# A change to a kernel

A Trainium2 kernel in raw Bass. Each change is traced through the code before it is run; then its result is given, and at the end why.

## The inputs

From the reference program:

~~~python
D_MODEL = 1024
BATCH = 1
SEQ = 256
DEPTH = 1
HEAD_DIM = 128
HEADS_PER_GROUP = 4
ATTN_GROUPS = ((128, 1), (512, 4), (2048, 16))
N_ATTN_GROUPS = len(ATTN_GROUPS)
ATTN_HEADS = HEADS_PER_GROUP * N_ATTN_GROUPS
ATTN_QK_WIDTH = ATTN_HEADS * HEAD_DIM
ATTN_OUT_WIDTH = HEADS_PER_GROUP * HEAD_DIM
BLOCK = 128
ROPE_THETA = 500000.0
ROPE_DIM = HEAD_DIM // 4
SSM_WIDTH = 512
SSM_GROUP = 16
SSM_GROUPS = SSM_WIDTH // SSM_GROUP
SSM_STATE = 64
DT_MIN = 0.001
DT_MAX = 0.1
D_FF = -(-8 * D_MODEL // (3 * 256)) * 256
PLE_DIM = 256
EPS = 1e-6
IN_WIDTH = 3 * ATTN_QK_WIDTH + SSM_WIDTH + 2 * D_MODEL
DEPTH_2 = 2
GRID_W = 64
CTX_LEN = 256
N_MIXERS = 4
Q_BLOCK = 128
ROPE_THETA_2 = 10000.0
NORM_EPS = 1e-6
CONV_WIDTH = 31
CONV_PAD = CONV_WIDTH // 2
GQA_HEADS = 16
GQA_KV_HEADS = 4
GQA_GROUP = GQA_HEADS // GQA_KV_HEADS
GQA_HEAD_DIM = D_MODEL // GQA_HEADS
POOL_WINDOWS = (2, 4, 8, 16)
POOL_GROUP = D_MODEL // len(POOL_WINDOWS)
MLA_HEADS = 16
MLA_NOPE = 64
MLA_V = 64
def setup_inputs(seed=0):
    out = dict(first_inputs(seed))
    for name, value in second_inputs(seed + 1).items():
        if name != "x":
            out[name + "_2"] = value
    return out
def setup_inputs(seed=0):
    import zlib
    import numpy as np
    out = dict(_drawn_inputs(seed))
    spreads = {}
    factors = {'g_mix': 3.822,
     'a_re': 8.0,
     'a_im': 3.353,
     'log_dt': 3.443,
     'b_re': 4.783,
     'b_im': 4.719,
     'c_re': 4.659,
     'c_im': 4.687,
     'ctx_2': 4.027,
     'norm1_g_2': 5.177,
     'conv_b_dw_2': 8.0,
     'conv_ln_g_2': 5.015,
     'conv_ln_b_2': 8.0,
     'gqa_q_norm_2': 8.0,
     'gqa_k_norm_2': 8.0}
    for name, (base, spread) in spreads.items():
        noise = np.random.default_rng([zlib.crc32(name.encode()), seed]).standard_normal(out[name].shape)
        drawn = base * np.exp(spread * noise) if base else spread * noise
        out[name] = __import__('jax').numpy.asarray(drawn.astype(out[name].dtype))
    for name, factor in factors.items():
        out[name] = (out[name] * factor).astype(out[name].dtype)
    return out
~~~

## The kernel

This version passes the check below. Parts that the changes do not touch are left out, as marked.

~~~python
from contextlib import ExitStack
import numpy as np
import concourse.bass as bass
from concourse import mybir
ALU = mybir.AluOpType
ACT = mybir.ActivationFunctionType
F32 = mybir.dt.float32
F32R = mybir.dt.float32r
I32 = mybir.dt.int32
AX_X = mybir.AxisListType.X
P = 128
TR = 8
D = 1024
KD = D // P
T1 = 256
HD = 128
NHG = 4
# ... lines 18 to 36 left out
PHASES = [("in", 28), ("attnproj", 2), ("glu", 4), ("out", 4), ("ffn", 22), ("down", 11), ("ple", 5),
          ("pw1", 8), ("pw2", 4), ("ff1a", 16), ("ff2a", 16), ("qkv", 6), ("wo", 4), ("ff1b", 16), ("ff2b", 16)]
FIRST = {}
_b = 0
for _name, _n in PHASES:
    FIRST[_name] = _b
# ... lines 43 to 46 left out
MODS = 48
HALVES = 48
class Pos:
    def __init__(self, b, l, i=0):
        self.b, self.l, self.q, self.k, self.h = b + 4 * i, l + 4 * i, b // 4 + i, b % 4, l // 2 + 2 * i
        self.least = l
def each_block(eng, phase, body, roll=True):
    b0, n = FIRST[phase], COUNT[phase]
    l = 0
    while l < n:
        if roll and l >= 4 and (b0 + l) % 4 == 0 and n - l >= 8:
            quads = (n - l - 1) // 4
            with eng.Fori(0, quads) as i:
                for k in range(4):
                    body(Pos(b0 + l + k, l + k, i))
            l += 4 * quads
# ... lines 63 to 76 stand in the diff
CW = sum(w for _, w in CONSTS)
def program(nc, I, out):
    ctx = ExitStack()
    with ctx:
        def sb(name, shape, dt=F32):
            return ctx.enter_context(nc.sbuf_tensor(name, shape, dt))
        def sem(name):
            return ctx.enter_context(nc.semaphore(name))
# ... lines 85 to 89 left out
        X = sb("X", [P, 2, KD, T1])
        cst = sb("cst", [P, CW])
        C = {}
# ... lines 93 to 97 left out
        rstd = sb("rstd", [P, 512])
# ... lines 99 to 101 left out
        scc = sb("scc", [P, 46])
        stat = sb("stat", [P, 64])
        A = sb("A", [P, 22016])
        def area(start, n):
            return A[:, start:start + n]
# ... lines 107 to 143 left out
        hid1 = area(0, DFF // P * T1)
        sg1 = area(6144, 1024).rearrange("p (r w) -> p r w", r=2)
        tg1 = area(7168, 1024).rearrange("p (r w) -> p r w", r=2)
        pin = area(8192, 512)
# ... lines 148 to 166 stand in the diff
        gtab = area(17408, 512).rearrange("p (s t) -> p s t", s=2)
        gt1 = area(4608, 1024).rearrange("p (r w) -> p r w", r=2)
# ... lines 169 to 172 left out
        pb = [ctx.enter_context(nc.psum_tensor(f"bank{n}", [P, 512], F32)) for n in range(8)]
        landed = [sem(f"raw_landed{n}") for n in range(RAW)]
        whi_ready = sem("whi_ready")
        wlo_ready = sem("wlo_ready")
        block_done = sem("block_done")
# ... lines 178 to 184 stand in the diff
        mod_ready = sem("mod_ready")
        x_landed = sem("x_landed")
        cst_landed = sem("cst_landed")
        ssm_landed = sem("ssm_landed")
        mask_landed = sem("mask_landed")
# ... lines 190 to 196 stand in the diff
        ctx_summed = sem("ctx_summed")
        ctx_std = sem("ctx_std")
# ... lines 199 to 204 left out
        nlo_ready = sem("nlo_ready")
        evac = {name: sem("evac_" + name) for name, _ in PHASES}
# ... lines 207 to 242 left out
        sig_ready = sem("sig_ready")
# ... lines 244 to 250 left out
        xlo_ready = sem("x_lo_ready")
        plep_ready = sem("plep_ready")
# ... lines 253 to 264 stand in the diff
        cen_ready = sem("centred_ready")
        vsq_ready = sem("var_sq_ready")
        vsum_done = sem("var_sum_done")
        lstd_ready = sem("ln_std_ready")
        lnx_ready = sem("ln_scaled_ready")
        lns_ready = sem("ln_silu_ready")
        lny_ready = sem("ln_silu_product_ready")
        lnhi_ready = sem("ln_hi_ready")
# ... lines 273 to 279 stand in the diff
        gq_n = sem("gq_normed")
        gq_rot = sem("gq_rotated")
# ... lines 282 to 321 left out
        def _(sync):
            def load(phase, p):
                if p.least >= 4 or FIRST[phase] >= 4:
                    sync.wait_ge(wlo_ready, p.b - 3)
                src = source(phase, p)
                dst = raw[:, p.k, :].rearrange("p (c m) -> p c m", c=src.shape[1])
                sync.dma_start(dst, src).then_inc(landed[p.k], 16)
            def load_mod(layer, t):
                ring_, landed_ = (modraw1, modraw1_landed) if layer else (modraw, modraw_landed)
                n = len(landed_)
# ... lines 332 to 339 stand in the diff
                    for l in range(28):
                        load(name, Pos(l, l))
                        if l == 1:
                            sync.dma_start(crw, I["ct"]).then_inc(ssm_landed, 16)
                            sync.dma_start(bl, I["bl"]).then_inc(ssm_landed, 16)
                        if 4 <= l:
                            load_mod(0, 2 * (l - 4))
                            load_mod(0, 2 * (l - 4) + 1)
                        if l == 4:
                            sync.dma_start(msk[:, 0:1152], I["masks"]).then_inc(mask_landed, 16)
                    continue
                if name == "out":
                    sync.wait_ge(s_used, TR)
                    sync.wait_ge(roped, 12)
                    sync.wait_ge(y_done, NTILE)
                    sync.dma_start(X[:, 1, :, :], I["ctx"]).then_inc(ctx_landed, 16)
# ... lines 356 to 376 stand in the diff
            sync.wait_ge(out_stored, 64)
        NU = [4, 4, 4, 8, 8, 8, 4]
# ... lines 379 to 382 left out
        SUM_BANK = [7, 0, 0, 2, 7, 7, 7]
# ... lines 384 to 401 left out
        def sums(pe, r):
            for u in range(NSQ[r]):
                pe.wait_ge(sq_ready, SQBASE[r] + u + 1)
                s = flat(SQ_AT[r], u)
                if NSQ[r] == 4:
                    mm = sum_pair(pe, pb[SUM_BANK[r]][:, 0:256], s, u)
                else:
                    mm = pe.matmul(pb[SUM_BANK[r]][:, :], C["ones"], s, start=(u == 0), stop=(u == 7))
                mm.then_inc(sq_used, 1)
        def std(act, r):
            w = 256 if NSQ[r] == 4 else 512
            act.wait_ge(sq_used, SQBASE[r + 1])
            act.activation(rstd[:, 0:w], pb[SUM_BANK[r]][:, 0:w], ACT.Sqrt, scale=1.0 / D, bias=epsb).then_inc(std_ready, 1)
        def hi_parts(act, r):
            for u in range(NU[r]):
                act.wait_ge(n_ready, NBASE[r] + u + 1)
                act.activation(ahi[:, 512 * u:512 * u + 512], flat(NB_AT[r], u), ACT.Copy).then_inc(nhi_ready, 1)
        def lo_parts(pool, r):
            for u in range(NU[r]):
                pool.wait_ge(nhi_ready, NBASE[r] - 4 * (r > 2) + u + 1)
                pool.tensor_tensor(alo[:, 512 * u:512 * u + 512], flat(NB_AT[r], u),
                                   ahi[:, 512 * u:512 * u + 512].bitcast(F32), ALU.subtract).then_inc(nlo_ready, 1)
        def wait_norm(pe, r, kc=None):
# ... lines 425 to 430 stand in the diff
        ROT_BANK = [0, 1, 0, 5, 4, 7]
        def units_of(l):
            return [e for e in range(6) if UNIT_BLOCK[e] == l]
        @block.scalar
        def _(act):
            chain = [0]
            def link(ins):
                chain[0] += 1
                ins.then_inc(ach, 1)
                act.wait_ge(ach, chain[0])
            def hi(p_b, q, k):
# ... lines 442 to 444 left out
                act.activation(whi[:, k % 2, :], raw[:, kk, :], ACT.Copy).then_inc(whi_ready, 1)
# ... lines 446 to 449 left out
            act.dma_start(cst[:, :], I["consts"]).then_inc(cst_landed, 16)
            act.dma_start(posw[:, 0, :].bitcast(I32), I["pos"]).then_inc(pos_landed, 16)
# ... lines 452 to 490 left out
            def attention_out(n):
                c0 = 2048 + 256 * (n // 2) + 128 * (n % 2)
                act.wait_ge(o_done, n + 1)
                act.activation(ahi[:, c0:c0 + 128], pb[6][:, 0:128], ACT.Copy).then_inc(ohi_ready, 1)
# ... lines 495 to 505 left out
            def yhi(c):
                act.wait_ge(gelu_ready, c + 1)
                act.activation(ahi[:, 3072 + 256 * c:3328 + 256 * c], u_s[:, c, :], ACT.Copy).then_inc(yhi_ready, 1)
            def mod_rows(layer, m):
                n = 6 * layer + m
# ... lines 511 to 518 stand in the diff
                    mod_rows(0, (l - 6) // 4)
                attention_early(l - GATE0)
                ahead(p)
                bank = pb[l % 2][:, :].rearrange("p (a t) -> p a t", a=2)
                act.wait_ge(block_done, p.b + 1)
                if l < Q0:
                    act.activation(u_s[:, 2 * l:2 * l + 2, :], bank, ACT.Copy).then_inc(evac["in"], 1)
                    if l == 1:
                        rotary_sines()
                elif l < K0:
                    act.activation(q_s[:, 2 * (l - Q0):2 * (l - Q0) + 2, :], bank, ACT.Copy).then_inc(evac["in"], 1)
                elif l < V0:
                    act.activation(k_s[:, 2 * (l - K0):2 * (l - K0) + 2, :], bank, ACT.Copy).then_inc(evac["in"], 1)
                elif l < GATE0:
                    if l == V0:
                        act.wait_ge(ct_ready, 1)
                    act.activation(v_s[:, :, 256 * (l - V0):256 * (l - V0) + 256], bank, ACT.Copy)\
                       .then_inc(evac["in"], 1)
# ... lines 537 to 615 left out
            for l in range(5):
# ... lines 617 to 623 left out
                else:
                    act.activation(area(8704 + 512 * (l - 1), 512), pb[3 + l][:, :], ACT.Sigmoid).then_inc(sig_ready, 1)
# ... lines 626 to 630 left out
            squares(act, 2, lambda u: [(evac["ple"], u + 1)])
            std(act, 2)
            last_ahead("ple")
            act.wait_ge(ctx_summed, 4)
            act.activation(rstd[:, 256:512], pb[1][:, 256:512], ACT.Sqrt, scale=1.0 / D, bias=epsb)\
# ... lines 636 to 674 stand in the diff
                    for m in range(2):
# ... lines 676 to 694 stand in the diff
                    act.wait_ge(vsum_done, u - 3)
# ... lines 696 to 702 stand in the diff
                   .then_inc(lns_ready, 1)
                if u >= 1:
                    v = u - 1
                    act.wait_ge(lny_ready, v + 1)
                    act.activation(ahi[:, 512 * v:512 * v + 512], cacc[:, v, :, :].rearrange("p s t -> p (s t)"),
                                   ACT.Copy).then_inc(lnhi_ready, 1)
            act.wait_ge(lny_ready, KD)
            act.activation(ahi[:, 512 * 7:4096], cacc[:, 7, :, :].rearrange("p s t -> p (s t)"),
                           ACT.Copy).then_inc(lnhi_ready, 1)
# ... lines 712 to 715 left out
            def relus(p):
# ... lines 717 to 719 left out
                for m in range(1 if one else 2):
                    if one:
                        n, w = p.l, 32 + p.l
                        par, src = (p.least % 2), pb[p.k]
                        first = p.least < 2
                    else:
                        n, w = p.l * 2 + m, p.l * 2 + m
                        par, src = m, pb[2 * p.k + m]
# ... lines 728 to 766 left out
            def head_std(e):
                n = UNITS[e]
                act.wait_ge(gq_ms, e + 1)
                act.activation(gsq[:, 512 * n:512 * n + 512], pb[MS_BANK[e]][:, :], ACT.Sqrt, scale=1.0 / 64,
                               bias=epsb).then_inc(gq_std, 1)
# ... lines 772 to 831 left out
        def _(dve):
            chain = [0]
            def link(ins):
                chain[0] += 1
                ins.then_inc(dch, 1)
                dve.wait_ge(dch, chain[0])
# ... lines 838 to 1126 left out
                    dve.tensor_tensor(xu, xu, s.rearrange("p (a t) -> p a t", a=2), ALU.add).then_inc(evac["ple"], 1)
# ... lines 1128 to 1133 left out
            def norm_mod(r, layer, shift, g):
# ... lines 1135 to 1138 left out
                for u in range(NU[r]):
                    nb = ring(NB_AT[r], u)
                    if u >= 4:
                        dve.wait_ge(nlo_ready, nb0 + u - 3)
# ... lines 1143 to 1147 left out
                    else:
                        link(dve.tensor_tensor(nb, X[:, 0, 2 * u:2 * u + 2, :],
                                               rstd[:, 0:256].unsqueeze(1).broadcast_to([P, 2, T1]), ALU.mult))
                        for a in range(2):
                            c = 2 * u + a
                            i = dve.tensor_scalar(nb[:, a, :], nb[:, a, :], amul[:, c, 0:1],
                                                  mods[:, layer, 8 * shift + c, 0:1], ALU.mult, ALU.add)
                    i.then_inc(n_ready, 1)
            last_ahead("ple")
            dve.wait_ge(ctx_std, 1)
# ... lines 1158 to 1195 stand in the diff
            dve.wait_ge(lstd_ready, 1)
            link(dve.reciprocal(rstd[:, :], rstd[:, :]))
            for u in range(KD):
                cu = cacc[:, u, :, :].rearrange("p s t -> p (s t)")
                link(dve.tensor_tensor(cu, cu, rstd[:, :], ALU.mult))
                dve.tensor_scalar(cu, cu, C["lng"][:, u:u + 1], C["lnb"][:, u:u + 1], ALU.mult, ALU.add)\
                   .then_inc(lnx_ready, 1)
                if u >= 1:
# ... lines 1204 to 1206 left out
                    dve.tensor_tensor(cv, cv, csq[:, v % 4, :], ALU.mult).then_inc(lny_ready, 1)
            cv = cacc[:, 7, :, :].rearrange("p s t -> p (s t)")
            dve.wait_ge(lns_ready, 8)
            dve.tensor_tensor(cv, cv, csq[:, 3, :], ALU.mult).then_inc(lny_ready, 1)
# ... lines 1211 to 1246 left out
            def head_rotate(e):
                n = UNITS[e]
                x = area(512 * n, 512)
                if n < 4:
                    part = x.rearrange("p (a t) -> p a t", a=2)
# ... lines 1252 to 1254 left out
                else:
                    part, rot = x[:, 0:256], pb[ROT_BANK[e]][:, 0:256]
# ... lines 1257 to 1320 left out
        def _(pool):
            chain = [0]
            def link(ins):
                chain[0] += 1
                ins.then_inc(pch, 1)
                pool.wait_ge(pch, chain[0])
# ... lines 1327 to 1382 left out
            for n in range(8):
                pool.wait_ge(evac["in"], GATE0 + n + 1)
# ... lines 1385 to 1394 left out
            hidden_lo(0, 0, 11, 512, hid1, 2048)
            pool.wait_ge(phi_ready, 1)
# ... lines 1397 to 1416 stand in the diff
                                   ahi[:, 512 * u:512 * u + 512].bitcast(F32), ALU.subtract).then_inc(lnlo_ready, 1)
            lo_parts(pool, 4)
# ... lines 1419 to 1442 left out
        def _(pe):
# ... lines 1444 to 1450 left out
            def feature_block(p, kn, outs, at, t, chunk_wait=None, free=False):
                pe.wait_ge(wlo_ready, p.b + 1)
                (wh, wl), w = tiles(p, kn)
                ms = range(w // P)
                for c, m in ([(c, m) for c in range(kn) for m in ms] if (chunk_wait or free) and t == 512 else
                             [(c, m) for m in ms for c in range(kn)]):
                    if chunk_wait and m == 0:
                        chunk_wait(c)
                    mm = three(outs(m), wh[:, c, P * m:P * m + P], wl[:, c, P * m:P * m + P],
                               ahi[:, at + t * c:at + t * c + t], alo[:, at + t * c:at + t * c + t],
                               c == 0, c == kn - 1)
                    if free and m == ms[-1] and c in (1, 3):
                        mm.then_inc(chunks_free, 1)
                mm.then_inc(block_done, 1)
            def token_block(p, t, na):
                pe.wait_ge(wlo_ready, p.b + 1)
                (wh, wl), _ = tiles(p, KD)
                for a in range(na):
                    for c in range(KD):
                        x0 = t * c + P * a
                        bank = pb[(p.l % 2 if na == 2 else 2 + a // 2)]
                        mm = three(bank[:, 256 * (a % 2):256 * (a % 2) + 256], ahi[:, x0:x0 + P], alo[:, x0:x0 + P],
                                   wh[:, c, :], wl[:, c, :], c == 0, c == KD - 1)
                mm.then_inc(block_done, 1)
            def row_block(p, at, t, last, bank0=0, tile_wait=None):
# ... lines 1476 to 1479 left out
                for c, m in ([(c, m) for m in range(8) for c in range(2)] if last else
# ... lines 1481 to 1484 left out
                    mm = three(o_, wh[:, c, P * m:P * m + P], wl[:, c, P * m:P * m + P],
                               ahi[:, s + t * c:s + t * c + t], alo[:, s + t * c:s + t * c + t],
                               p.least == 0 and c == 0 and m % per == 0, last and c == 1,
                               skip_group_check=True)
# ... lines 1489 to 1507 stand in the diff
                pick = C["ident"].rearrange("p (g w) -> p g w", g=4)[:, :, 0:2]
                for n in range(2):
                    x0 = 256 + 16 * m + 8 * n
                    mm = pe.matmul(pb[7][:, x0:x0 + 8], modrow[layer][:, m % 2, P * n:P * n + P], pick,
                                   start=True, stop=True)
                mm.then_inc(mod_turned, 1)
            pe.wait_ge(cst_landed, 16)
            sums(pe, 0)
            def ssm_bu(j):
                r = 32 * (j % 4)
                if j == 0:
                    pe.wait_ge(ssm_landed, 32)
                    pe.wait_ge(evac["in"], 2)
                if j >= 2:
                    pe.wait_ge(bu_used, j - 1)
                for s in range(2):
                    mm = pe.matmul(half(2 + 2 * (j % 2), s), bl[r:r + 32, j // 4, s, :], u_s[r:r + 32, j // 4, :],
                                   start=True, stop=True)
                mm.then_inc(bu_done, 1)
            def ssm_y(j):
# ... lines 1528 to 1533 left out
                for s in range(2):
                    mm = pe.matmul(pb[6][r:r + 32, 256 * (c % 2):256 * (c % 2) + 256], ct[:, s, j, :],
# ... lines 1536 to 1544 left out
            def scores(n):
# ... lines 1546 to 1550 left out
                for kt in range(1 + qt):
                    for g in range(NG):
                        mm = pe.matmul(pb[4 + kt][:, P * g:P * g + P], q_s[:, NHG * g + h, P * qt:P * qt + P],
                                       k_s[:, NHG * g + h, P * kt:P * kt + P], start=True, stop=True)
                mm.then_inc(s_done, 1)
            def turn_probs(n):
# ... lines 1557 to 1559 left out
                for kt in range(1 + n % 2):
                    for g in range(NG):
                        x0 = 384 * kt + P * g
                        mm = pe.transpose(pb[2 + kt][:, P * g:P * g + P], pr[:, n % 2, x0:x0 + P], C["ident"])
                mm.then_inc(pt_done, 1)
            def weigh(n):
# ... lines 1566 to 1572 left out
                for kt in range(1 + qt):
                    for g in range(NG):
                        mm = pe.matmul(pb[6][:, 0:128], v_s[:, kt, P * (NHG * g + h):P * (NHG * g + h) + P],
# ... lines 1576 to 1626 left out
            def pe_ffn(p):
                if p.least >= 4:
                    pe.wait_ge(evac["ffn"], 2 * p.h - 2)
                feature_block(p, KD, lambda m: half(p.k, m), 0, T1,
                              (lambda c: wait_norm(pe, 1, c)) if p.least == 0 else None)
# ... lines 1632 to 1636 left out
            for l in range(5):
# ... lines 1638 to 1640 left out
                else:
                    feature_block(p, KD, lambda m: half(3 + l, m), 0, T1,
# ... lines 1643 to 1647 left out
                        sum_pair(pe, pb[1][:, 256:512], flat(SQ_AT[3], u), u).then_inc(ctx_summed, 1)
# ... lines 1649 to 1660 stand in the diff
                    t = pieces.pop(0)
                    most -= 1
# ... lines 1663 to 1692 stand in the diff
                p = Pos(FIRST["pw2"] + l, l)
# ... lines 1694 to 1698 left out
                feature_block(p, KD, lambda m: pb[2 * p.k + m][:, :], 0, 512,
                              (lambda c: pe.wait_ge(lnlo_ready, c + 1)) if l == 0 else None)
            pe.wait_ge(evac["pw2"], 8)
            sums(pe, 4)
            def pe_ff1(p, one, r):
                if p.least >= 4:
                    pe.wait_ge(relu_ready, 32 + p.l - 3 if one else 2 * p.l - 6)
                feature_block(p, KD, (lambda m: half(p.k, m)) if one else (lambda m: pb[2 * p.k + m][:, :]), 0,
                              T1 if one else 512, (lambda c: wait_norm(pe, r, c)) if p.least == 0 else None,
                              not one and p.least == 15)
            each_block(pe, "ff1a", lambda p: pe_ff1(p, False, 4))
            def pe_ff2(p, name, n, at, t):
                pe.wait_ge(hlo_ready, n + 1 + p.l)
                row_block(p, at, t, p.least == COUNT[name] - 1, 0 if t == 512 else 4,
                          (lambda m: pe.wait_ge(relu_ready, 25 + m)) if t == 512 and p.least == 0 else None)
# ... lines 1714 to 1731 left out
            for l in range(7):
# ... lines 1733 to 1737 left out
                elif l < 6:
                    pe.wait_ge(wlo_ready, p.b + 1)
                    (wh, wl), _ = tiles(p, KD)
                    for m in range(2):
                        for c in range(KD):
                            mm = three(half(2 + l, m), wh[:, c, P * m:P * m + P], wl[:, c, P * m:P * m + P],
# ... lines 1744 to 1752 left out
            def gscores(h):
# ... lines 1754 to 1765 left out
                for qt in range(2):
                    mm = pe.matmul(pb[2 * (h % 2) + qt][:, :], qg[l0:l0 + 64, c, P * qt:P * qt + P],
# ... lines 1768 to 1830 left out
    return dict(ident=np.eye(P, dtype=f), ones=np.ones((P, P), f), halves=halves, rotg=rot, invf=invf), \
        gtab, np.concatenate(masks, axis=1)
def kernel(**a):
# ... lines 1834 to 1841 left out
        return np.concatenate([chunked(v[0]), chunked(v[1])], axis=1)
    parts = dict(own)
    parts.update(
        gmix=chunked(a["g_mix"][0]), gffn=chunked(a["g_ffn"][0]), gfinal=chunked(a["g_final"]),
        convb=chunked(a["conv_b_dw_2"][0]), lng=chunked(a["conv_ln_g_2"][0]), lnb=chunked(a["conv_ln_b_2"][0]),
# ... lines 1847 to 1858 left out
    for part, (b, c) in enumerate(((a["b_re"], a["c_re"]), (a["b_im"], a["c_im"]))):
        b4 = b[0].reshape(4, 4, 2, 64, 16)
        c4 = c[0].reshape(NTILE, 2, 16, 64)
        for g in range(2):
            bl[:, :, g, :, part, g, :] = b4[:, :, g].transpose(1, 0, 3, 2)
            ct[g, :, part, :, g, :] = c4[:, g].transpose(2, 0, 1)
    bl = np.ascontiguousarray(bl.transpose(0, 2, 3, 1, 4, 5, 6)).reshape(P, 1024)
    ct = ct.reshape(P, 1024)
# ... lines 1867 to 1882 stand in the diff
        sent[f"in_{name}"] = v
        aps[name] = nc.dram_tensor(f"in_{name}", v.shape, mybir.dt.from_np(v.dtype), kind="ExternalInput").ap()
    out = nc.dram_tensor("out_t", (P, KD, T1), F32, kind="ExternalOutput").ap()
# ... lines 1886 to 1889 left out
~~~

## The check

Each version is built for the chip and then run in the instruction-level simulator with its race detector on. The run must end, and the outputs must be finite and agree with the reference within bounds. A version can fail by a data race, a semaphore race, a deadlock, NaN or inf, wrong values, a read of memory that it has not written, or a refusal by the build. The simulator fills memory that was never written with NaN and refuses most reads of bytes that still belong to an earlier tile.

## Change 1, to the kernel above

~~~diff
--- before.py
+++ after.py
@@ -63,14 +63,11 @@
         else:
             body(Pos(b0 + l, l))
             l += 1
-CONV_DVE = [(0, 0, 2), (2, 0, 2), (4, 0, 2), (5, 0, 2), (6, 0, 1)]
-CONV_POOL = [(1, 0, 2), (3, 0, 2), (6, 1, 1)]
-CONV_PE = [7]
 TAPS = 31
-CONV_ORDER = [0, 2, 1, 4, 3, 7, 5, 6]
-MOD_BEFORE = 12
-MOD_EVERY = 4
-MOD_AFTER = 13
+TAP_GROUPS = 8
+PADW = 288
+SHIFTW = 284
+MOD_IN_CONV = [2, 2, 2, 3, 3, 3, 3, 3]
 CONSTS = [("ident", 128), ("ones", 128), ("halves", 128), ("rotg", 128), ("invf", 1),
           ("gmix", 8), ("gffn", 8), ("gfinal", 8), ("convb", 8), ("lng", 8), ("lnb", 8), ("g1", 16), ("g2", 16),
           ("bmod", 96), ("qn", 1), ("kn", 1), ("dskip", 4), ("lr", 16), ("li", 16), ("ldt", 16), ("cc", 16)]
@@ -148,19 +145,18 @@
         plep = area(6144, 2048)
         hid = area(0, 32 * 512)
         rl = area(16384, 1024).rearrange("p (r w) -> p r w", r=2)
-        UPW = T1 + 30
-        upad = area(0, 16 * UPW).rearrange("p (c s t) -> p c s t", c=KD, s=2)
-        cacc = area(16 * UPW, 4096).rearrange("p (c s t) -> p c s t", c=KD, s=2)
-        SB2 = 16 * UPW + 4096
-        wdw = area(SB2, KD * 31).rearrange("p (c j) -> p c j", c=KD)
-        sgc = area(SB2 + 248, 1024).rearrange("p (r w) -> p r w", r=2)
-        ctp = area(SB2 + 248 + 1024, 1024).rearrange("p (r w) -> p r w", r=2)
-        mean_s = area(SB2 + 2296, 512)
-        csq = area(SB2 + 2808, 2048).rearrange("p (r w) -> p r w", r=4)
-        modrow = [t.rearrange("p (r w) -> p r w", r=2) for t in (rstd[:, :], area(SB2 + 4856, 512))]
-        diag = area(14336, 1024).rearrange("p (r w) -> p r w", r=8)
-        assert SB2 + 4856 + 512 <= 14336
-        modraw1 = area(15872, 6144).rearrange("p (r w) -> p r w", r=6)
+        cacc = area(0, 4096).rearrange("p (c s t) -> p c s t", c=KD, s=2)
+        stage = area(4096, 4 * 2 * PADW).rearrange("p (r m s t) -> p r m s t", r=2, m=2, s=2)
+        sgc = area(6400, 1024).rearrange("p (r w) -> p r w", r=2)
+        taps = area(7424, 4096).rearrange("p (r g q w) -> p r g q w", r=4, g=TAP_GROUPS, q=4)
+        shifted = area(11520, 2 * 16 * SHIFTW).rearrange("p (r q m s t) -> p r q m s t", r=2, q=4, m=2, s=2)
+        csq = area(11520, 2048).rearrange("p (r w) -> p r w", r=4)
+        mean_s = area(13568, 512)
+        assert 11520 + 2 * 16 * SHIFTW <= 20608
+        mr1 = sb("modraw1", [P, 3, 1024])
+        mw1 = sb("modrow1", [P, 2, 256])
+        modrow = [rstd[:, :].rearrange("p (r w) -> p r w", r=2), mw1]
+        modraw1 = [mr1[:, 0, :], mr1[:, 1, :], mr1[:, 2, :], area(20608, 1024)]
         qg = area(0, 2048).rearrange("p (c t) -> p c t", c=8)
         kg = area(2048, 1024).rearrange("p (c t) -> p c t", c=2)
         vg = area(3072, 1024).rearrange("p (a w) -> p a w", a=4)
@@ -178,7 +174,7 @@
         bank_done = sem("bank_done")
         chunks_free = sem("chunks_free")
         modraw_landed = [sem(f"modraw_landed{n}") for n in range(2)]
-        modraw1_landed = [sem(f"modraw1_landed{n}") for n in range(6)]
+        modraw1_landed = [sem(f"modraw1_landed{n}") for n in range(4)]
         modraw_used = sem("modraw_used")
         modrow_ready = sem("modrow_ready")
         mod_turned = sem("mod_turned")
@@ -190,7 +186,8 @@
         pos_landed = sem("pos_landed")
         ctx_landed = sem("ctx_landed")
         p_landed = sem("p_landed")
-        dw_landed = sem("dw_landed")
+        taps_landed = [sem(f"taps_landed{n}") for n in range(4)]
+        shifted_landed = [sem(f"shifted_landed{n}") for n in range(2)]
         gtab_landed = sem("gtab_landed")
         out_stored = sem("out_stored")
         ctx_squares = sem("ctx_squares")
@@ -253,12 +250,7 @@
         am_ready = sem("amul_ready")
         pad_ready = sem("pad_ready")
         u_ready = sem("conv_in_ready")
-        cp_ready = sem("conv_product_ready")
-        cp_used = sem("conv_product_used")
-        conv_pool = sem("conv_pool")
-        conv_dve = sem("conv_dve")
-        diag_ready = sem("diag_ready")
-        tap_done = sem("tap_done")
+        conv_done = sem("conv_chunk_done")
         conv_out = sem("conv_out")
         msum_done = sem("mean_done")
         mean_ready = sem("mean_ready")
@@ -273,7 +265,6 @@
         lnlo_ready = sem("ln_lo_ready")
         relu_ready = sem("relu_ready")
         hid_sq = sem("hidden_ready")
-        conv_init = sem("conv_init")
         gq_sq = sem("gq_squares")
         gq_ms = sem("gq_sums")
         gq_std = sem("gq_std")
@@ -332,8 +323,15 @@
                 if t >= n:
                     sync.wait_ge(modraw_used, layer * HALVES + t - n + 1)
                 m, c = divmod(t, KD)
-                sync.dma_start(ring_[:, t % n, :], I["w_mod"][layer][P * c:P * c + P, D * m:D * m + D])\
-                    .then_inc(landed_[t % n], 16)
+                dst = ring_[t % n] if layer else ring_[:, t % n, :]
+                sync.dma_start(dst, I["w_mod"][layer][P * c:P * c + P, D * m:D * m + D]).then_inc(landed_[t % n], 16)
+            def load_taps(c):
+                if c == 0:
+                    sync.wait_ge(evac["ple"], 4)
+                    sync.wait_ge(nlo_ready, 16)
+                if c >= 4:
+                    sync.wait_ge(conv_done, c - 3)
+                sync.dma_start(area(7424 + 1024 * (c % 4), 1024), I["w_dw"][c]).then_inc(taps_landed[c % 4], 16)
             sync.dma_start(X[:, 0, :, :], I["x"]).then_inc(x_landed, 16)
             for name, _ in PHASES:
                 if name == "in":
@@ -356,21 +354,36 @@
                     sync.wait_ge(o_done, TR)
                     sync.dma_start(pin, I["p"]).then_inc(p_landed, 16)
                 if name == "pw1":
-                    for l in range(8):
+                    for l in range(6):
                         load(name, Pos(FIRST[name] + l, l))
                         if l == 4:
-                            sync.wait_ge(nlo_ready, 16)
-                        if l >= 4:
-                            load_mod(1, l - 4)
-                    load_mod(1, 4)
-                    load_mod(1, 5)
-                else:
-                    each_block(sync, name, lambda p: load(name, p))
+                            load_taps(0)
+                            load_taps(1)
+                            for t in range(3):
+                                load_mod(1, t)
+                    t = 3
+                    for l in range(6, 8):
+                        load_mod(1, t)
+                        load_mod(1, t + 1)
+                        t += 2
+                        load(name, Pos(FIRST[name] + l, l))
+                    for c in range(2, KD):
+                        load_taps(c)
+                        for _ in range(MOD_IN_CONV[c]):
+                            load_mod(1, t)
+                            t += 1
+                        if c >= 6:
+                            load("pw2", Pos(FIRST["pw2"] + c - 6, c - 6))
+                    continue
                 if name == "pw2":
-                    for t in range(6, HALVES):
+                    for l in range(2, 4):
+                        load(name, Pos(FIRST[name] + l, l))
+                    for t in range(t, HALVES):
                         load_mod(1, t)
                     sync.wait_ge(modraw_used, 2 * HALVES)
                     sync.dma_start(gtab, I["gtab"]).then_inc(gtab_landed, 16)
+                    continue
+                each_block(sync, name, lambda p: load(name, p))
             for u in range(4):
                 sync.wait_ge(evac["ff2b"], 2 * (u + 1))
                 sync.dma_start(out[:, 2 * u:2 * u + 2, :], X[:, 0, 2 * u:2 * u + 2, :]).then_inc(out_stored, 16)
@@ -425,6 +438,10 @@
             n = NU[r] if kc is None else (kc // 2 + 1 if NU[r] == 4 else kc + 1)
             pe.wait_ge(nlo_ready, NBASE[r] - 4 * (r > 2) + n)
         epsb = stat[:, 60:61]
+        def pw1_bank(l):
+            return 4 * (l // 2 % 2) + 2 * (l % 2) if l < 6 else 2 * (l % 2)
+        def half(bank, m):
+            return pb[bank][:, 256 * m:256 * m + 256]
         UNITS = [4, 5, 0, 1, 2, 3]
         UNIT_BLOCK = [0, 0, 2, 3, 4, 5]
         MS_BANK = [0, 1, 2, 3, 2, 3]
@@ -511,8 +528,8 @@
                 act.wait_ge(modraw_used, HALVES * layer + KD * (m + 1))
                 if m >= 2:
                     act.wait_ge(mod_turned, n - 1)
-                bank = pb[2 + m % 2] if layer else pb[7]
-                act.activation(modrow[layer][:, m % 2, :], bank[:, 0:256], ACT.Copy).then_inc(modrow_ready, 1)
+                sums_ = half(6, m % 2) if layer else pb[7][:, 0:256]
+                act.activation(modrow[layer][:, m % 2, :], sums_, ACT.Copy).then_inc(modrow_ready, 1)
             for l in range(28):
                 p = Pos(l, l)
                 if l % 4 == 2 and l > 2:
@@ -636,39 +653,26 @@
                .then_inc(ctx_std, 1)
             squares(act, 3, lambda u: [(n_ready, NBASE[2] + u + 1)])
             std(act, 3)
-            act.dma_start(wdw, I["w_dw"]).then_inc(dw_landed, 16)
             hi_parts(act, 3)
             ph[0] = "pw1"
-            taps = [(i, j) for i in range(len(CONV_POOL)) for j in range(TAPS)]
-            def diagonal(i):
-                if i >= 8:
-                    act.wait_ge(tap_done, i - 7)
-                act.activation(diag[:, i % 8, :], C["ident"], ACT.Copy,
-                               scale=wdw[:, CONV_PE[i // TAPS], i % TAPS:i % TAPS + 1]).then_inc(diag_ready, 1)
-            def convolved(n):
-                c = CONV_PE[n]
-                act.wait_ge(tap_done, TAPS * (n + 1))
-                act.activation(cacc[:, c, :, :], pb[n][:, :].rearrange("p (s t) -> p s t", s=2), ACT.Identity,
+            def shift_copies(h):
+                act.wait_ge(u_ready, 2 * h + 2)
+                if h >= 2:
+                    act.wait_ge(conv_done, 2 * h - 2)
+                for j in range(4):
+                    for q in range(4):
+                        act.dma_start(shifted[32 * j:32 * j + 32, h % 2, q, :, :, :],
+                                      stage[32 * q:32 * q + 32, h % 2, :, :, j:j + SHIFTW])\
+                           .then_inc(shifted_landed[h % 2], 16)
+            def convolved(c):
+                act.wait_ge(conv_done, c + 1)
+                act.activation(cacc[:, c, :, :], pb[4 + c % 2][:, :].rearrange("p (s t) -> p s t", s=2), ACT.Identity,
                                bias=C["convb"][:, c:c + 1]).then_inc(conv_out, 1)
-            def products(p, most):
-                while taps and most > 0 and (p is None or CONV_POOL[taps[0][0]][0] // 2 * 2 + 1 < p.l):
-                    i, j = taps.pop(0)
-                    c, s, ns = CONV_POOL[i]
-                    most -= 1
-                    src = upad[:, c, s:s + ns, j:j + T1]
-                    if j == 0:
-                        act.wait_ge(dw_landed, 16)
-                        act.wait_ge(pad_ready, 1)
-                        act.wait_ge(u_ready, c + 1)
-                        act.activation(cacc[:, c, s:s + ns, :], src, ACT.Identity, bias=C["convb"][:, c:c + 1],
-                                       scale=wdw[:, c, 0:1]).then_inc(conv_init, 1)
-                        continue
-                    n = (TAPS - 1) * i + j - 1
-                    if n >= 2:
-                        act.wait_ge(cp_used, n - 1)
-                    act.activation(ctp[:, n % 2, 0:T1 * ns].rearrange("p (s t) -> p s t", s=ns), src, ACT.Copy,
-                                   scale=wdw[:, c, j:j + 1]).then_inc(cp_ready, 1)
             def act_pw1(p):
+                h = p.least // 2
+                if p.least == 7:
+                    convolved(0)
+                    convolved(1)
                 ahead(p)
                 if p.least % 2:
                     act.wait_ge(block_done, p.b + 1)
@@ -676,19 +680,16 @@
                         n = p.l - 1 + m
                         if n >= 2:
                             act.wait_ge(u_ready, n - 1)
-                        act.activation(sgc[:, m, :], pb[2 * p.k + m][:, :], ACT.Sigmoid).then_inc(sig_ready, 1)
-                products(p, 7)
+                        act.activation(sgc[:, m, :], pb[pw1_bank(p.least) + m][:, :], ACT.Sigmoid).then_inc(sig_ready, 1)
+                    shift_copies(h)
             each_block(act, "pw1", act_pw1, roll=False)
             mod_rows(1, 0)
-            for i in range(len(CONV_PE) * TAPS):
-                diagonal(i)
-                products(None, 1)
-            products(None, 6)
-            convolved(0)
-            for m in range(1, 4):
-                products(None, 5)
-                mod_rows(1, m)
-            products(None, 1000)
+            for c in range(2, KD):
+                convolved(c)
+                if c == 4:
+                    mod_rows(1, 1)
+            mod_rows(1, 2)
+            mod_rows(1, 3)
             for u in range(KD):
                 act.wait_ge(cen_ready, u + 1)
                 if u >= 4:
@@ -696,7 +697,7 @@
                 act.activation(csq[:, u % 4, :], cacc[:, u, :, :].rearrange("p s t -> p (s t)"), ACT.Square)\
                    .then_inc(vsq_ready, 1)
             act.wait_ge(vsum_done, KD)
-            act.activation(rstd[:, :], pb[6][:, :], ACT.Sqrt, scale=1.0 / D, bias=epsb).then_inc(lstd_ready, 1)
+            act.activation(rstd[:, :], pb[1][:, :], ACT.Sqrt, scale=1.0 / D, bias=epsb).then_inc(lstd_ready, 1)
             for u in range(KD):
                 act.wait_ge(lnx_ready, u + 1)
                 act.activation(csq[:, u % 4, :], cacc[:, u, :, :].rearrange("p s t -> p (s t)"), ACT.Sigmoid)\
@@ -1158,38 +1159,24 @@
             link(dve.reciprocal(rstd[:, 256:512], rstd[:, 256:512]))
             norm_mod(3, 0, 0, C["g1"][:, 0:8])
             ph[0] = "pw1"
-            taps = [(i, j) for i in range(len(CONV_DVE)) for j in range(TAPS)]
-            def convolve(p, most):
-                while taps and most > 0 and (p is None or CONV_DVE[taps[0][0]][0] // 2 * 2 + 1 <= p.l):
-                    i, j = taps.pop(0)
-                    c, s, ns = CONV_DVE[i]
-                    most -= 1
-                    src, acc = upad[:, c, s:s + ns, j:j + T1], cacc[:, c, s:s + ns, :]
-                    if j == 0:
-                        dve.wait_ge(dw_landed, 16)
-                        dve.wait_ge(pad_ready, 1)
-                        dve.wait_ge(u_ready, c + 1)
-                        link(dve.tensor_scalar(acc, src, wdw[:, c, 0:1], C["convb"][:, c:c + 1], ALU.mult, ALU.add))
-                    elif j < 30:
-                        link(dve.scalar_tensor_tensor(acc, src, wdw[:, c, j:j + 1], acc, ALU.mult, ALU.add))
-                    else:
-                        dve.scalar_tensor_tensor(acc, src, wdw[:, c, j:j + 1], acc, ALU.mult, ALU.add)\
-                           .then_inc(conv_dve, 1)
             def dve_pw1(p):
                 if p.least % 2:
+                    h = p.least // 2
+                    if p.least == 1:
+                        dve.wait_ge(pad_ready, 1)
+                    if h >= 2:
+                        dve.wait_ge(shifted_landed[h % 2], 256)
                     for m in range(2):
                         c = p.l - 1 + m
                         dve.wait_ge(sig_ready, 15 + c + 1)
-                        dve.tensor_tensor(upad[:, c, :, 15:15 + T1],
+                        dve.tensor_tensor(stage[:, h % 2, m, :, 15:15 + T1],
                                           sgc[:, m, :].rearrange("p (s t) -> p s t", s=2),
-                                          pb[2 * ((p.k + 3) % 4) + m][:, :].rearrange("p (s t) -> p s t", s=2),
+                                          pb[pw1_bank(p.least - 1) + m][:, :].rearrange("p (s t) -> p s t", s=2),
                                           ALU.mult).then_inc(u_ready, 1)
                 ahead(p)
-                convolve(p, 10)
             each_block(dve, "pw1", dve_pw1, roll=False)
-            convolve(None, 1000)
             dve.wait_ge(msum_done, 1)
-            link(dve.tensor_scalar(mean_s, pb[6][:, :], 1.0 / D, None, ALU.mult))
+            link(dve.tensor_scalar(mean_s, pb[0][:, :], 1.0 / D, None, ALU.mult))
             for u in range(KD):
                 cu = cacc[:, u, :, :].rearrange("p s t -> p (s t)")
                 dve.tensor_tensor(cu, cu, mean_s, ALU.subtract).then_inc(cen_ready, 1)
@@ -1397,20 +1384,11 @@
             pool.tensor_tensor(alo[:, 3584:4096], pin, ahi[:, 3584:4096].bitcast(F32), ALU.subtract)\
                 .then_inc(plo_ready, 1)
             pool.wait_ge(evac["ple"], 4)
-            pool.memset(upad[:, :, :, 0:15], 0.0)
-            pool.memset(upad[:, :, :, 15 + T1:UPW], 0.0).then_inc(pad_ready, 1)
+            for r in range(2):
+                pool.memset(stage[:, r, :, :, 0:15], 0.0)
+                i = pool.memset(stage[:, r, :, :, 15 + T1:PADW], 0.0)
+            i.then_inc(pad_ready, 1)
             lo_parts(pool, 3)
-            for i, (c, s, ns) in enumerate(CONV_POOL):
-                acc = cacc[:, c, s:s + ns, :]
-                pool.wait_ge(conv_init, i + 1)
-                for j in range(1, 31):
-                    n = 30 * i + j - 1
-                    pool.wait_ge(cp_ready, n + 1)
-                    if j > 1:
-                        pool.wait_ge(cp_used, n)
-                    pool.tensor_tensor(acc, acc, ctp[:, n % 2, 0:T1 * ns].rearrange("p (s t) -> p s t", s=ns),
-                                       ALU.add)\
-                        .then_inc(cp_used, 1)
             for u in range(KD):
                 pool.wait_ge(lnhi_ready, u + 1)
                 pool.tensor_tensor(alo[:, 512 * u:512 * u + 512], cacc[:, u, :, :].rearrange("p s t -> p (s t)"),
@@ -1489,19 +1467,18 @@
                     if last and c == 1 and m % per == per - 1 and m < 7:
                         mm.then_inc(bank_done, 1)
                 mm.then_inc(block_done, 1)
-            def half(bank, m):
-                return pb[bank][:, 256 * m:256 * m + 256]
             def mod_piece(layer, t):
                 m, c = divmod(t, KD)
-                bank = pb[2 + m % 2] if layer else pb[7]
+                sums_ = half(6, m % 2) if layer else pb[7][:, 0:256]
                 ring_, landed_ = (modraw1, modraw1_landed) if layer else (modraw, modraw_landed)
                 r, k = divmod(t, len(landed_))
+                w = ring_[k] if layer else ring_[:, k, :]
                 if c == 0 and m >= 1 + layer:
                     pe.wait_ge(modrow_ready, 6 * layer + m - layer)
                 pe.wait_ge(landed_[k], 16 * (r + 1))
                 for n in range(4):
-                    mm = pe.matmul(bank[32 * n:32 * n + 32, 0:256], scc[:, 2 * c:2 * c + 32],
-                                   ring_[:, k, 256 * n:256 * n + 256], start=(c == 0), stop=(c == KD - 1))
+                    mm = pe.matmul(sums_[32 * n:32 * n + 32, :], scc[:, 2 * c:2 * c + 32],
+                                   w[:, 256 * n:256 * n + 256], start=(c == 0), stop=(c == KD - 1))
                 mm.then_inc(modraw_used, 1)
             def mod_turn(layer, m):
                 pe.wait_ge(modrow_ready, 6 * layer + m + 1)
@@ -1649,12 +1626,6 @@
             sums(pe, 2)
             pe.wait_ge(std_ready, 3)
             sums(pe, 3)
-            for l in range(8):
-                p = Pos(FIRST["pw1"] + l, l)
-                if l >= 4:
-                    pe.wait_ge(u_ready, 2 * ((l - 4) // 2 + 1))
-                feature_block(p, KD, lambda m: pb[2 * p.k + m][:, :], 0, 512,
-                              (lambda c: wait_norm(pe, 3, c)) if l == 0 else None)
             pieces = list(range(HALVES))
             def mod_pieces(most):
                 while pieces and most > 0:
@@ -1663,30 +1634,49 @@
                     mod_piece(1, t)
                     if t % KD == 5 and KD < t < 5 * KD:
                         mod_turn(1, t // KD - 1)
-            mod_pieces(MOD_BEFORE)
+            def pw1_block(l):
+                p = Pos(FIRST["pw1"] + l, l)
+                if l >= 4:
+                    pe.wait_ge(u_ready, 6 if l >= 6 else 2)
+                feature_block(p, KD, lambda m: pb[pw1_bank(l) + m][:, :], 0, 512,
+                              (lambda c: wait_norm(pe, 3, c)) if l == 0 else None)
+            def convolve(c):
+                r, m = c // 2 % 2, c % 2
+                pe.wait_ge(taps_landed[c % 4], 16 * (c // 4 + 1))
+                if m == 0:
+                    pe.wait_ge(shifted_landed[r], 256 * (c // 4 + 1))
+                if c == 0:
+                    pe.wait_ge(u_ready, 4)
+                if c >= 2:
+                    pe.wait_ge(conv_out, c - 1)
+                for g in range(TAP_GROUPS):
+                    for q in range(4):
+                        mm = pe.matmul(pb[4 + c % 2][32 * q:32 * q + 32, :], taps[:, c % 4, g, q, :],
+                                       shifted[:, r, q, m, :, 4 * g:4 * g + T1], start=(g == 0),
+                                       stop=(g == TAP_GROUPS - 1))
+                mm.then_inc(conv_done, 1)
+            def channel_sum(c):
+                pe.wait_ge(conv_out, c + 1)
+                return pe.matmul(pb[0][:, :], C["ones"], cacc[:, c, :, :], start=(c == 0), stop=(c == KD - 1))
+            for l in range(6):
+                pw1_block(l)
+            for c in range(2):
+                convolve(c)
+                mod_pieces(MOD_IN_CONV[c])
+            for l in range(6, 8):
+                pw1_block(l)
             pe.wait_ge(u_ready, KD)
-            for i in range(len(CONV_PE) * TAPS):
-                n, j = divmod(i, TAPS)
-                pe.wait_ge(diag_ready, i + 1)
-                pe.matmul(pb[n][:, :], diag[:, i % 8, :], upad[:, CONV_PE[n], :, j:j + T1],
-                          start=(j == 0), stop=(j == TAPS - 1)).then_inc(tap_done, 1)
-                if i % MOD_EVERY == MOD_EVERY - 1:
-                    mod_pieces(1)
-            mod_pieces(MOD_AFTER)
-            for i, c in enumerate(CONV_ORDER):
-                for n, part in enumerate(CONV_DVE):
-                    if part[0] == c:
-                        pe.wait_ge(conv_dve, n + 1)
-                for n, part in enumerate(CONV_POOL):
-                    if part[0] == c:
-                        pe.wait_ge(cp_used, (TAPS - 1) * (n + 1))
-                if c in CONV_PE:
-                    pe.wait_ge(conv_out, CONV_PE.index(c) + 1)
-                mm = pe.matmul(pb[6][:, :], C["ones"], cacc[:, c, :, :], start=(i == 0), stop=(i == KD - 1))
-            mm.then_inc(msum_done, 1)
+            for c in range(2, KD):
+                convolve(c)
+                mod_pieces(MOD_IN_CONV[c])
+                channel_sum(c - 2)
+            mod_pieces(4)
+            channel_sum(6)
+            channel_sum(7).then_inc(msum_done, 1)
+            mod_pieces(4)
             for u in range(KD):
                 pe.wait_ge(vsq_ready, u + 1)
-                pe.matmul(pb[6][:, :], C["ones"], csq[:, u % 4, :], start=(u == 0), stop=(u == KD - 1))\
+                pe.matmul(pb[1][:, :], C["ones"], csq[:, u % 4, :], start=(u == 0), stop=(u == KD - 1))\
                   .then_inc(vsum_done, 1)
             mod_pieces(HALVES)
             for l in range(4):
@@ -1867,16 +1857,23 @@
     wq = a["gqa_w_qkv_2"][0]
     wqkv = np.concatenate([wq[:, :D].reshape(D, 2, 2, 4, 64).transpose(0, 1, 3, 2, 4).reshape(D, D), wq[:, D:]], axis=1)
     wo = a["gqa_w_o_2"][0].reshape(2, 2, 4, 64, D).transpose(0, 2, 1, 3, 4).reshape(D, D)
+    w_taps = np.zeros((TAP_GROUPS * 4, D), f)
+    w_taps[:TAPS] = a["conv_w_dw_2"][0]
+    w_taps = w_taps.reshape(TAP_GROUPS, 4, KD, 4, 32)
+    tap_blocks = np.zeros((KD, 4, 32, TAP_GROUPS, 4, 32), f)
+    for ch in range(32):
+        tap_blocks[:, :, ch, :, :, ch] = w_taps[..., ch].transpose(2, 1, 0, 3)
+    tap_blocks = tap_blocks.reshape(KD, P, 1024)
     arrays = dict(
         x=tokens(a["x"][0]), ctx=tokens(a["ctx_2"][0]), p=tokens(a["p"][0, 0]).reshape(P, 512), consts=consts,
         bl=bl, ct=ct, pos=np.broadcast_to(a["positions"], (32, T1)), gtab=gtab, masks=masks,
-        w_dw=a["conv_w_dw_2"][0].T.reshape(KD, P, 31).transpose(1, 0, 2),
+        w_dw=tap_blocks,
         w_in=a["w_in"][0], w_attn_proj=a["w_attn_proj"][0], w_glu_a=a["w_glu_a"][0], w_glu_b=a["w_glu_b"][0],
         w_out=a["w_out"][0], w_ffn_gate=a["w_ffn_gate"][0], w_ffn_up=a["w_ffn_up"][0],
         w_ffn_down=a["w_ffn_down"][0], w_ple_gate=a["w_ple_gate"][0], w_ple_proj=a["w_ple_proj"][0],
         pw1=a["conv_w_pw1_2"][0], pw2=a["conv_w_pw2_2"][0], w_qkv=wqkv, w_o=wo,
         w_mod=a["w_mod_2"], w_ff1=a["w_ff1_2"], w_ff2=a["w_ff2_2"])
-    nc = bacc.Bacc("TRN2", target_bir_lowering=False, num_devices=1)
+    nc = bacc.Bacc("TRN2", target_bir_lowering=False, num_devices=1, dynamic_dma_scratch_size=1024)
     aps, sent = {}, {}
     for name, v in arrays.items():
         v = np.ascontiguousarray(v)
~~~

### Trace

1. The diff, in order.
- Constants: the four convolution lists go; `TAP_GROUPS=8`, `PADW=288`, `SHIFTW=284` and `MOD_IN_CONV` come in.
- Buffers: `upad`, `wdw`, `ctp` and `diag` go. `cacc` moves to 0..4096, `stage` to 4096..6400, `sgc` to 6400, `taps` to 7424..11520, `shifted` to 11520..20608. `mr1` and `mw1` are new tensors, and `modraw1` has four slots.
- Semaphores: `taps_landed[4]`, `shifted_landed[2]` and `conv_done` replace the product and tap counters.
- Sync queue: `load_taps` is added; pw1 and pw2 loads interleave with modulation loads.
- Banks: `pw1_bank` is new. Layer-1 modulation sums move from `pb[2 + m % 2]` to `half(6, m % 2)`.
- ACT: shift copies by DMA and `convolved(c)`. DVE: gating into `stage`. Pool: pads only.
- PE: convolution as 32-column matmuls; sums in banks 0 and 1.
- Host: `tap_blocks`, and DMA scratch 1024.

2. Convolution arithmetic. `w_taps` has axes [g, j, c, q, ch]; `.transpose(2, 1, 0, 3)` of the ch slice gives [c, j, g, q], so partition 32j+ch holds tap 4g+j on the diagonal of column group q. `shifted[32j.., q]` is `stage[32q.., j:j+284]`. The product at t is the sum of w[4g+j]·stage[t+4g+j]. The furthest column is 28+255=283 of 284; the furthest stage column is 286 of 288, inside the zeroed tail 271..288. Tap 31 has weight zero on finite data. The values agree.

3. PSUM groups of `convolve`. Eight g trips write four 32-partition quadrants of `pb[4 + c % 2]` with `start=(g == 0)`. The Trainium skill on PSUM states that the clear covers the bank times the quadrants written, so four groups in four quadrants do not clear each other.

4. pw1 banks. Blocks 0..3 take banks 0-1, 2-3, 4-5, 6-7; blocks 4, 5 take 0-3; blocks 6, 7 take 0-3 again. Are banks 0-3 free at l=4? `u_ready >= 2` follows the DVE product of h=0, which follows both sigmoids, so 0-3 are read. At l=6, `u_ready >= 6` covers h=2. `convolve(0)` waits `u_ready >= 4`, so banks 4-7 have been read before convolution or modulation uses them. Closed.

5. `shifted` and `stage` reuse. Sixteen copies of 16 give 256 per half. Copies for h=2 wait `conv_done >= 2`, and those convolutions waited for 256 on slot 0, so no increments of two halves mix. DVE at h=2 waits 256 on slot 0 before rewriting `stage` slot 0; h=3 does so on slot 1. The wait `256 * (c // 4 + 1)` is 512 for c=4. Closed.

6. Could the new queues deadlock? Load t=4 waits `modraw_used >= 49`, met by piece 0 after `convolve(0)`, which needs blocks 0..5, the taps and the h=0 copies. Load t=6 needs 51, and four pieces run before block 6. Tap 4 waits `conv_done >= 1`. Pieces finished after c=0..7 are 2, 4, 6, 9, 12, 15, 18, 21. `mod_rows(1, 0)` needs 8 and gets them after `convolve(3)`, which needs `conv_out >= 2`, given before it. `mod_rows(1, 1)` needs 16, met after `convolve(6)`, which needs `conv_out >= 5`; ACT has given five by then. No cycle appears.

7. Layer-1 modulation in bank 6. ACT runs
`act.wait_ge(modraw_used, HALVES * layer + KD * (m + 1))`, then reads `half(6, m % 2)`. PE guards a new m with
`if c == 0 and m >= 1 + layer: pe.wait_ge(modrow_ready, 6 * layer + m - layer)`.
For layer 1 that guard is skipped at m=1 and at m=2 waits only for 7, row m=0. This fitted the two separate banks `pb[2]` and `pb[3]` before. Now both parities share bank 6.

8. First trips by hand. After `convolve(3)`, `mod_pieces(3)` runs t=6, 7, 8. Piece t=7 raises `modraw_used` to 56, which releases ACT's read of bank 6, columns 0..255, all partitions. Piece t=8 is m=1, c=0, writing bank 6, columns 256..511, in all four quadrants.

9. Does anything hold t=8 back until the ACT read ends? Its only wait is `pe.wait_ge(landed_[k], 16 * (r + 1))`: slot 0, value 48. That load waits `modraw_used >= 53`, met by piece 4, and does not depend on ACT's read. ACT's preceding work, `convolved(1)`, gives `conv_out` 2, and nothing from `modrow_ready` reaches PE here. Nothing orders the read and the write.

10. Is that a fault when the columns differ? The Trainium skill on PSUM says that a TensorE write and a ScalarE access on one bank and quadrant at once collide even at disjoint columns, and that the guard belongs on bank and quadrant. The pair here shares all four quadrants.

11. A later trip repeats it. At t=16 (m=2) PE waits `modrow_ready >= 7`, already met, while `mod_rows(1, 1)` is released by `modraw_used` 64, from t=15. In `mod_pieces` after `convolve(6)`, t=15, 16, 17 run together, so half 0 is written while half 1 is read. At t=24 the guard is 8, satisfied before `mod_rows(1, 2)` reads. The accumulated values themselves stay sound, because each m is complete before the next start clears bits.

12. Remaining places. Bank 0 sums start after `u_ready >= 8`, so every gating read is over. `csq` and `mean_s` overlay `shifted` slot 0, but are written after `msum_done`, behind all convolutions. `stage` overlaps `plep` at 6144..6400, and its pads wait `evac["ple"] >= 4`, the four additions. The norm rings' addresses are left out, as is the total of SBUF; the tensors add 14 KiB, and the reduced scratch is the evident offset, so no total can be formed.

13. Forecast: values, counters and queue order hold on the printed lines. The fault met is the unordered ACT read and PE write of bank 6, first at piece 8 and again at piece 16, a PSUM bank conflict that the detector should report. The remaining doubt is whether it counts disjoint halves of a bank.

Verdict before the run: it fails with a data race (chance of passing: 17 in 100).

### Result

The version deadlocked.

~~~text
DeadlockException: Deadlock detected!
simulate(): machine quiescent with 18 timeline(s) still parked — deadlock:
  core 0 I-1426: parked on SemWait { wait: SyncWait { sync_type: semaphore, id: 100, ant_name: Some("raw_landed0"), wait_mode: sem_ge_imm, wait_value: Some(352), wait_reg: None }, receive_overhead_ns: 4 }
  core 0 I-3249: parked on SemWait { wait: SyncWait { sync_type: semaphore, id: 104, ant_name: Some("whi_ready"), wait_mode: sem_ge_imm, wait_value: Some(85), wait_reg: None }, receive_overhead_ns: 7 }
  core 0 I-353: parked on SemWait { wait: SyncWait { sync_type: semaphore, id: 115, ant_name: Some("modraw_used"), wait_mode: sem_ge_imm, wait_value: Some(53), wait_reg: None }, receive_overhead_ns: 0 }
  core 0 I-4581: parked on SemWait { wait: SyncWait { sync_type: semaphore, id: 219, ant_name: Some("ln_hi_ready"), wait_mode: sem_ge_imm, wait_value: Some(1), wait_reg: None }, receive_overhead_ns: 35 }
[cut]
~~~

## Trying a fix

The message is cut. `raw_landed0` 352 is the 22nd load of that slot, block 84, the first of pw2; `whi_ready` 85 waits for its cast. `modraw_used` 53 is the sync queue at `load_mod(1, 8)`, needing piece 4. The change put block 84's load behind that, at `c >= 6`. ACT's `ahead(p)`, likely two blocks ahead, waits for it before block 7's sigmoids; so `u_ready` 8, `convolve(2)` and piece 4 never come. Repair: issue both pw2 loads before `load_taps(2)`; their `wlo_ready` waits need no later piece. Same slip: `mod_rows(1, 3)` needs 32 pieces before the squares, but PE runs 21+4+4=29 before `vsq_ready`; the old 12+7+13 was 32. Steps 7-11's bank sharing, not reached, goes too: odd rows return to `pb[3]`.

~~~diff
--- before.py
+++ after.py
@@ -368,4 +368,6 @@
                         t += 2
                         load(name, Pos(FIRST[name] + l, l))
+                    for l in range(2):
+                        load("pw2", Pos(FIRST["pw2"] + l, l))
                     for c in range(2, KD):
                         load_taps(c)
@@ -373,6 +375,4 @@
                             load_mod(1, t)
                             t += 1
-                        if c >= 6:
-                            load("pw2", Pos(FIRST["pw2"] + c - 6, c - 6))
                     continue
                 if name == "pw2":
@@ -529,5 +529,5 @@
                 if m >= 2:
                     act.wait_ge(mod_turned, n - 1)
-                sums_ = half(6, m % 2) if layer else pb[7][:, 0:256]
+                sums_ = pb[6 - 3 * (m % 2)][:, 0:256] if layer else pb[7][:, 0:256]
                 act.activation(modrow[layer][:, m % 2, :], sums_, ACT.Copy).then_inc(modrow_ready, 1)
             for l in range(28):
@@ -1470,5 +1470,5 @@
             def mod_piece(layer, t):
                 m, c = divmod(t, KD)
-                sums_ = half(6, m % 2) if layer else pb[7][:, 0:256]
+                sums_ = pb[6 - 3 * (m % 2)][:, 0:256] if layer else pb[7][:, 0:256]
                 ring_, landed_ = (modraw1, modraw1_landed) if layer else (modraw, modraw_landed)
                 r, k = divmod(t, len(landed_))
@@ -1674,5 +1674,5 @@
             channel_sum(6)
             channel_sum(7).then_inc(msum_done, 1)
-            mod_pieces(4)
+            mod_pieces(7)
             for u in range(KD):
                 pe.wait_ge(vsq_ready, u + 1)
~~~

Blocks 84 and 85 now wait only for `wlo_ready` 81 and 82, so ACT reaches the last sigmoids and piece 4 follows. With 21+4+7=32 pieces, `modraw_used` reaches 80 before PE waits for `vsq_ready`. Bank 3 is free from piece 8, since `u_ready` 8 has passed; pw2 reuses it as before the change. Doubts are the left-out `ahead` depth, norm ring addresses and a race hidden behind the deadlock. Chance of passing: 70 in 100.

The patched version passed the check.

The run confirms that the deadlock is gone; the patched version was not run on a chip. The patch cures the cycle. It gives up the interleaving of two pw2 loads with the c = 6 and 7 taps. It adds no wait of its own, but `load_taps(2)` and the loads after it now stand behind the waits for `wlo_ready` 81 and 82. Blocks 84 and 85 do not wait only for those two counts: they also stand behind `load_mod(1, 3)` to `load_mod(1, 6)`, whose last wait, `modraw_used` 51, is met by piece 2 before block 6. The 32-piece count and the `pb[3]` move were not tested alone. The depth of `ahead` and bank 3's reuse "as before the change" rest on left-out lines.

## Why change 1 failed

The rule comes from the code: the sync queue issues in program order, so a load behind a waiting load inherits that wait. Before the change, six modulation slots let `load_mod(1, 0)` to `load_mod(1, 5)` go without a piece, and the pw2 loads came next, ahead of the first wait on `modraw_used` for layer 1. A chip would hang too: the waits cannot be met on any timing (not run).

The trace in hindsight. Step 6 went wrong. It counted pieces and `conv_out`, then wrote "No cycle appears", without following `load("pw2", ...)` to `ahead(p)`. It also stopped its count at `mod_rows(1, 1)`, so it missed the shortage of pieces at `mod_rows(1, 3)`, a second cycle that stood behind the first and was not reached. Step 9 repeats the slip: "met by piece 4" ignores that piece 4 comes after `pe.wait_ge(u_ready, KD)`.

Two printed facts point to the first cycle: `ahead(p)` precedes the last sigmoids in `act_pw1`, and the next phase's load comes after a modulation load that waits for a piece behind those sigmoids. The lookahead distance, and that `ahead` reaches into the next phase, stand on left-out lines. If it does reach over, one block suffices: `ahead(p)` at block 7 then means b = 84. The parked waits for `raw_landed0` 352 and `modraw_used` 53 together bear this out.

The bank 6 conflict of steps 7 to 11 was not reached by the failing run, since t = 8 never loaded. In the patched version odd m uses `pb[3]`, and the guard then fits again. Whether the detector would have reported the conflict is not shown. Step 13 was false where it said that counters and queue order hold, and the verdict named a data race where the run deadlocked.

To carry over. When a load is moved behind a waiting load on one in-order queue, follow that wait to its producer and check that the producer does not itself depend, through any engine's queue, on the moved load. A prefetch for a later phase is one such path.
